# A change to a kernel

A Trainium2 kernel in raw Bass. Each change is traced through the code before it is run; then its result is given, and at the end why.

## The inputs

From the reference program:

~~~python
D_MODEL = 1024
BATCH = 1
SEQ = 256
DEPTH = 2
D_FF = 2816
D_MIX = D_MODEL
POOL_CH = D_MIX // 2
POOL_WINDOWS = (2, 4, 8, 16)
POOL_GROUPS = len(POOL_WINDOWS)
POOL_GC = POOL_CH // POOL_GROUPS
CONV_CH = D_MIX - POOL_CH
CONV_WIDTH = 31
AB_IN = POOL_CH + 2 * CONV_CH
SGU_CH = D_MIX
SGU_HEADS = 8
SGU_HC = SGU_CH // SGU_HEADS
CHUNK = 128
N_EVEN = (DEPTH + 1) // 2
N_ODD = DEPTH // 2
EPS = 1e-6
kernel_name = "hybrid_pool_conv_sgu_macaron"
_drawn_inputs = setup_inputs
def setup_inputs(seed: int = 0) -> dict:
    key = jax.random.key(seed)
    ks = iter(jax.random.split(key, 32))
    def nrm(shape, scale):
        return jax.random.normal(next(ks), shape, jnp.float32) * scale
    def gain(shape):
        return 1.0 + nrm(shape, 0.05)
    return {
        "x": nrm((BATCH, SEQ, D_MODEL), 1.0),
        "ffn1_norm": gain((DEPTH, D_MODEL)),
        "ffn1_w_in": nrm((DEPTH, D_MODEL, 2 * D_FF), D_MODEL ** -0.5),
        "ffn1_w_out": nrm((DEPTH, D_FF, D_MODEL), D_FF ** -0.5),
        "mix_norm": gain((DEPTH, D_MODEL)),
        "ffn2_norm": gain((DEPTH, D_MODEL)),
        "ffn2_w_in": nrm((DEPTH, D_MODEL, 2 * D_FF), D_MODEL ** -0.5),
        "ffn2_w_out": nrm((DEPTH, D_FF, D_MODEL), D_FF ** -0.5),
        "ab_w_in": nrm((N_EVEN, D_MODEL, AB_IN), D_MODEL ** -0.5),
        "pool_w": nrm((N_EVEN, POOL_GROUPS, POOL_GC, POOL_GC), POOL_GC ** -0.5),
        "pool_b": nrm((N_EVEN, POOL_GROUPS, POOL_GC), 0.02),
        "pool_scale": 0.5 + nrm((N_EVEN, POOL_CH), 0.05),
        "conv_w": nrm((N_EVEN, CONV_WIDTH, CONV_CH), CONV_WIDTH ** -0.5),
        "conv_b": nrm((N_EVEN, CONV_CH), 0.02),
        "conv_ln_g": gain((N_EVEN, CONV_CH)),
        "conv_ln_b": nrm((N_EVEN, CONV_CH), 0.02),
        "ab_w_out": nrm((N_EVEN, D_MIX, D_MODEL), D_MIX ** -0.5),
        "sgu_w_in": nrm((N_ODD, D_MODEL, 2 * SGU_CH), D_MODEL ** -0.5),
        "sgu_ln_g": gain((N_ODD, SGU_CH)),
        "sgu_ln_b": nrm((N_ODD, SGU_CH), 0.02),
        "sgu_w": nrm((N_ODD, SGU_HEADS, CHUNK, CHUNK), CHUNK ** -0.5),
        "sgu_b": 1.0 + nrm((N_ODD, SGU_HEADS, CHUNK), 0.05),
        "sgu_w_out": nrm((N_ODD, SGU_CH, D_MODEL), SGU_CH ** -0.5),
        "final_norm": gain((D_MODEL,)),
    }
def setup_inputs(seed=0):
    import zlib
    import numpy as np
    out = dict(_drawn_inputs(seed))
    spreads = {}
    factors = {'pool_b': 7.805,
     'conv_b': 3.172,
     'conv_ln_b': 6.462,
     'sgu_ln_g': 3.727,
     'sgu_ln_b': 8.0,
     'sgu_b': 3.485}
    for name, (base, spread) in spreads.items():
        noise = np.random.default_rng([zlib.crc32(name.encode()), seed]).standard_normal(out[name].shape)
        drawn = base * np.exp(spread * noise) if base else spread * noise
        out[name] = __import__('jax').numpy.asarray(drawn.astype(out[name].dtype))
    for name, factor in factors.items():
        out[name] = (out[name] * factor).astype(out[name].dtype)
    return out
~~~

## The kernel

This version passes the check below. Parts that the changes do not touch are left out, as marked.

~~~python
from contextlib import ExitStack
import concourse.bass as bass
from concourse import mybir
ALU = mybir.AluOpType
ACT = mybir.ActivationFunctionType
F32 = mybir.dt.float32
F32R = mybir.dt.float32r
I32 = mybir.dt.int32
P = 128
EPS = 1e-6
POOL_WINDOWS = (2, 4, 8, 16)
# ... lines 12 to 17 stand in the diff
    return count if i is None else i * per + count
def hybrid_trunk(nc, x, ffn1_norm, ffn1_w_in, ffn1_w_out, mix_norm, ffn2_norm, ffn2_w_in, ffn2_w_out,
                 ab_w_in, pool_w, pool_b, pool_scale, conv_w, conv_b, conv_ln_g, conv_ln_b, ab_w_out,
                 sgu_w_in, sgu_ln_g, sgu_ln_b, sgu_w, sgu_b, sgu_w_out, final_norm, out):
    _, T, D = x.shape
    TT = T // P
    KD = D // P
    FF = ffn1_w_out.shape[1]
    STEPS = FF // WIDTH
    POOL_CH = pool_scale.shape[1]
    CONV_CH = conv_b.shape[1]
    TAPS = conv_w.shape[1]
    CT = CONV_CH // P
# ... lines 31 to 36 left out
    stages = [("ffn", ffn1_w_in[0], ffn1_w_out[0], ffn1_norm[0]), ("mix0", None, None, mix_norm[0]),
              ("ffn", ffn2_w_in[0], ffn2_w_out[0], ffn2_norm[0]),
              ("ffn", ffn1_w_in[1], ffn1_w_out[1], ffn1_norm[1]), ("mix1", None, None, mix_norm[1]),
              ("ffn", ffn2_w_in[1], ffn2_w_out[1], ffn2_norm[1])]
# ... lines 41 to 56 stand in the diff
        if kind == "mix0":
            order += [("pooled", 0), ("pooled", 1), ("pool", 0), ("pool", 1), "var", "spread"]
        if kind == "mix1":
            order += [("spatial_w", 0), ("spatial_w", 1)] + [("spatial", j) for j in range(4)]
    small = {name: n for n, name in enumerate(order)}
    with ExitStack() as ctx:
        def sb(name, shape, dt=F32):
            return ctx.enter_context(nc.sbuf_tensor(name, shape, dt))
        def sem(name):
            return ctx.enter_context(nc.semaphore(name))
        raw = sb("raw", [P, RAW, SLAB])
        w_hi = sb("w_hi", [P, RING, SLAB], F32R)
        w_lo = sb("w_lo", [P, RING, SLAB], F32R)
        xres = sb("xres", [P, TT, D])
        xs = sb("xs", [P, TT, D])
        xn_hi = sb("xn_hi", [P, KD, T], F32R)
        xn_lo = sb("xn_lo", [P, KD, T], F32R)
        act_hi = sb("act_hi", [P, KD, T], F32R)
        act_lo = sb("act_lo", [P, KD, T], F32R)
        sgh = sb("sgh", [P, 2, 2, T])
        gain = sb("gain", [P, 2, D])
        scratch = sb("scratch", [P, 6144])
        ident = sb("ident", [P, P])
# ... lines 80 to 85 left out
        cnt_i = sb("cnt_i", [P, 16], I32)
        share = sb("share", [P, G, 16])
        pool_bias = sb("pool_bias", [P, G])
# ... lines 89 to 100 stand in the diff
        LEAD = TAPS - 1
        o = 0
# ... lines 103 to 110 left out
        conv_in = space(CT * (LEAD + T)).rearrange("p (c t) -> p c t", c=CT)
# ... lines 112 to 121 left out
        DIAGS = 2 * D // P
# ... lines 123 to 136 left out
        raw_landed = [sem(f"raw_landed{i}") for i in range(RAW)]
        hi_half = sem("hi_half")
        lo_half = sem("lo_half")
        hi_split = sem("hi_split")
# ... lines 141 to 146 stand in the diff
        h_done = sem("h_done")
        consts = sem("consts")
# ... lines 149 to 156 left out
        small_full = sem("small_full")
        small_free = sem("small_free")
# ... lines 159 to 180 left out
        scaled = [sem(f"scaled{h}") for h in range(2)]
        out_landed = sem("out_landed")
# ... lines 183 to 193 stand in the diff
                if k == 3:
                    sp.wait_ge(slab_used, base[2])
                sp.dma_start(gain[:, k % 2, :], gains[k].rearrange("(a d) -> a d", a=1).broadcast_to([P, D]))\
                    .then_inc(gain_landed[k % 2], 16)
            def in_view(w):
# ... lines 199 to 222 stand in the diff
                        sp.dma_start(tap_rows, conv_w[0]).then_inc(mix0_landed, 16)
                        rows = [pool_b[0], pool_scale[0].rearrange("(c p) -> c p", p=P),
# ... lines 225 to 227 left out
                        for r, src in enumerate(rows):
                            sp.dma_start(col_rows[r * CT:(r + 1) * CT, :], src).then_inc(mix0_landed, 16)
                    with sp.Fori(1, (STEPS - 3) // 2) as i:
                        turn(i, i)
                    if k == 2:
                        sp.wait_ge(slab_used, base[2])
# ... lines 234 to 237 left out
                        sp.dma_start(scratch[:, 4096:4096 + HEADS * P],
                                     sgu_b[0].rearrange("(a h) s -> a (h s)", a=1).broadcast_to([P, HEADS * P]))\
# ... lines 240 to 268 stand in the diff
                    sp.wait_ge(scaled[h], t + 1)
                    sp.dma_start(out[0, t * P:(t + 1) * P, h * HALF:(h + 1) * HALF],
                                 xs[:, t, h * HALF:(h + 1) * HALF]).then_inc(out_landed, 16)
            sp.wait_ge(out_landed, 16 * 2 * TT)
        @block.gpsimd
        def _(pool):
            pool.memset(minus_half[:, :], -0.5).then_inc(consts, 1)
            pool.memset(ident[:, :], 0.0).then_inc(consts, 1)
# ... lines 277 to 315 left out
            for k in range(len(stages) + 1):
# ... lines 317 to 320 left out
                kind = stages[k][0] if k < len(stages) else None
# ... lines 322 to 328 left out
                    root(0, TT)
        @block.scalar
# ... lines 331 to 337 stand in the diff
                if n == 0:
                    o = SLAB // 2
                    act.activation(w_hi[:, 0, 0:o], raw[:, 0, 0:o], ACT.Copy).then_inc(hi_half, 1)
                act.activation(w_hi[:, n % RING, o:], raw[:, n % RAW, o:], ACT.Copy).then_inc(hi_split, 1)
            def split_to(n):
                nonlocal nxt
                while nxt <= min(n, TOTAL - 1):
                    split(nxt)
                    nxt += 1
            def norm(k, t):
# ... lines 348 to 374 left out
            def gate(n, f, func, i=None, per=2):
                act.wait_ge(slab_used, at(n + 1, RING, i))
# ... lines 377 to 418 stand in the diff
                    act.wait_ge(consts, CONSTS)
                    act.activation(conv_in[:, 0:2, LEAD:], tp[n % 2][:, :].rearrange("p (j t) -> p j t", j=2),
                                   ACT.Copy).then_inc(small_free, 1)
                    split_to(b + 5)
                    def build_taps(lo, hi):
                        for m in range(lo, hi):
# ... lines 425 to 427 left out
                            act.activation(tap_diag(m), ident[:, :], ACT.Copy, scale=taps[:, c, q:q + 1])\
                                .then_inc(tap_built, 1)
                    gate(b + 2, f + 1, ACT.Sigmoid)
# ... lines 431 to 441 stand in the diff
                        n = small[("pooled", j)]
                        act.wait_ge(small_full, n + 1)
                        act.activation(pooled[:, 2 * j:2 * j + 2, :],
                                       tp[n % 2][:, :].rearrange("p (g t) -> p g t", g=2), ACT.Copy)\
                            .then_inc(small_free, 1)
                    build_taps(TAPS, TAPS + 8)
                    for j in range(2):
                        n = small[("pool", j)]
                        act.wait_ge(small_full, n + 1)
# ... lines 451 to 468 left out
                    for c in range(CT):
                        if c < 2:
                            act.wait_ge(yn_ready, 1)
                        else:
                            act.wait_ge(small_free, small["spread"] + 1)
                        act.activation(sq[:, c, :], y[:, c, :], ACT.Silu, bias=cols[:, 4, c:c + 1],
                                       scale=cols[:, 3, c:c + 1]).then_inc(post_ready, 1)
                        if c % 2:
                            act.wait_ge(post_ready, c + 1)
                            act.activation(act_hi[:, 3 + c:5 + c, :], sq[:, c - 1:c + 1, :], ACT.Copy)\
# ... lines 479 to 491 stand in the diff
                        act.wait_ge(slab_used, b + 5 + j)
                        act.activation(uT[:, 2 * j:2 * j + 2, :], bank[:, :, :], ACT.Gelu).then_inc(free, 1)
                        split_to(b + (10, 11, 11, 12)[j])
# ... lines 495 to 503 left out
        def _(dve):
# ... lines 505 to 518 left out
            def split_to(n):
                nonlocal nxt
                while nxt <= min(n, TOTAL - 1):
                    split(nxt)
                    nxt += 1
            def own(instruction):
                nonlocal steps
                steps += 1
                instruction.then_inc(dve_step, 1)
                return steps
# ... lines 529 to 560 left out
            def final(t):
# ... lines 562 to 564 left out
                for h in range(2):
# ... lines 566 to 571 left out
                    dve.scalar_tensor_tensor(out=xh, in0=acc[t][h][:, :], scalar=0.5, in1=xh,
                                             op0=ALU.mult, op1=ALU.add).then_inc(x_ready, 1)
# ... lines 574 to 580 left out
                root_wait(dve.tensor_scalar(ms_eps[:, t:t + 1], ms[:, t, 0:1], ms[:, t, 1:2], EPS,
                                            ALU.add, ALU.add))
# ... lines 583 to 598 stand in the diff
                dve.wait_ge(consts, CONSTS - 1)
                for g, w in enumerate(POOL_WINDOWS):
# ... lines 601 to 606 left out
            for k, (kind, *_) in enumerate(stages):
                b, f, e = base[k], fill0[k], ffn0[k]
                norm(k, 0)
                split_to(b)
                norm(k, 1)
# ... lines 612 to 644 stand in the diff
                        dve.tensor_copy(taps[:, :, :],
                                        tp[n % 2][:, 0:CT * TAPS].rearrange("p (c k) -> p c k", c=CT))\
                            .then_inc(small_free, 1)
                        n = small["columns"]
                        dve.wait_ge(small_full, n + 1)
                        dve.tensor_copy(cols[:, :, :], tp[n % 2][:, 0:5 * CT].rearrange("p (r c) -> p r c", c=CT))\
                            .then_inc(small_free, 1)
# ... lines 652 to 659 stand in the diff
                    last = {}
                    def tap(c):
# ... lines 662 to 674 left out
                    dve.wait_ge(small_free, small[("hidden", k)] + 1)
# ... lines 676 to 682 stand in the diff
                        for c in (0, 2, 1) if q - 5 < TAPS - SHARED else (0, 1):
# ... lines 684 to 713 left out
                    dve.wait_ge(small_full, n + 1)
# ... lines 715 to 718 left out
                    for j in range(2):
                        dve.wait_ge(mix_hi, j + 3)
                        dve.tensor_tensor(act_lo[:, 4 + 2 * j:6 + 2 * j, :], sq[:, 2 * j:2 * j + 2, :],
                                          act_hi[:, 4 + 2 * j:6 + 2 * j, :].bitcast(F32), ALU.subtract)\
# ... lines 723 to 734 stand in the diff
                    dve.wait_ge(dve_step, s)
# ... lines 736 to 740 left out
                    for t in range(TT):
                        dve.wait_ge(dve_step, s - 1 + t)
                        dve.scalar_tensor_tensor(out=xs[:, t, :], in0=xs[:, t, :], scalar=rstd[:, t:t + 1],
                                                 in1=ln_b, op0=ALU.mult, op1=ALU.add).then_inc(v_ready, 1)
# ... lines 745 to 773 left out
        def _(pe):
            def three(dst, s_hi, s_lo, m_hi, m_lo, start, stop):
                pe.matmul(dst, s_hi, m_hi, start=start, stop=False)
                pe.matmul(dst, s_hi, m_lo, start=False, stop=False)
                return pe.matmul(dst, s_lo, m_hi, start=False, stop=stop)
            def slab_ready(n, i=None):
                pe.wait_ge(lo_split, at(n + 1, RING, i))
            def slab_in(n, bank, between=None):
                for j in range(2):
                    if between is not None and j == 1:
                        between()
                    for c in range(KD):
                        o = c * WIDTH + j * P
# ... lines 787 to 803 stand in the diff
                tok = slice(t * P, (t + 1) * P)
                for c in range(2):
                    if between is not None and c == 1:
                        between()
                    for h in range(2):
                        o = slice(c * D + h * HALF, c * D + (h + 1) * HALF)
                        mm = three(acc[t][h][:, :], act_hi[:, tile + c, tok], act_lo[:, tile + c, tok],
# ... lines 811 to 814 left out
            def small_bank(name):
                n = small[name]
                if n >= 2:
                    pe.wait_ge(small_free, n - 1)
                return tp[n % 2]
            def transposes(k, t, halves=(0, 1)):
                for h in halves:
                    bank = small_bank(("norm", k, t, h))
                    pe.wait_ge(xs_ready, 4 * k + 2 * t + h + 1)
                    for c in range(4):
# ... lines 825 to 850 stand in the diff
                for j in range(2):
                    for t in range(TT):
                        o = j * T + t * P
                        mm = pe.transpose(bank[:, o:o + P], sgh[:, 1, t, j * P:(j + 1) * P], ident[:, :])
                mm.then_inc(small_full, 1)
            def open_bank(n, which, f, i=None, per=2):
                bank, free = ((ga, ga_free), (ub, ub_free))[which]
                slab_ready(n, i)
                pe.wait_ge(free, at(f, per, i))
# ... lines 860 to 869 stand in the diff
                        between = half = None
                        if last and t == TT - 1:
                            if k + 1 < len(stages):
                                between = lambda: transposes(k + 1, 0)
                            else:
                                half = half_out
                        mm = slab_out(n, t, tile, start == n, last, between, half)
                        if t == TT - 1:
                            mm.then_inc(slab_used, 1)
                    if t == 0:
                        mm.then_inc(first_out, 1)
# ... lines 881 to 887 left out
            warm_up(WARM_UP)
# ... lines 889 to 919 stand in the diff
                        for c in range(CT):
                            mm = pe.transpose(bank[:, c * TAPS:(c + 1) * TAPS], tap_rows[:, c * P:(c + 1) * P],
                                              ident[0:TAPS, 0:TAPS])
# ... lines 923 to 939 stand in the diff
                            pe.wait_ge(tap_built, m + 1)
                            pe.matmul(ga[:, 0, :] if c == CT - 1 else ub[:, 1, :], tap_diag(m),
                                      conv_in[:, c, q:q + T], start=m in (0, TAPS),
                                      stop=q == TAPS - 1).then_inc(tap_used, 1)
                    pe.wait_ge(ub_free, f + 2)
                    pe.wait_ge(ga_free, f + 3)
                    convolve(0, DIAGS)
                    pe.wait_ge(window_done, 2)
                    pe.wait_ge(ub_free, f + 3)
                    for j in range(2):
                        bank = small_bank(("pooled", j))
# ... lines 951 to 976 left out
                    bank = small_bank("var")
                    for t in range(TT):
                        for c in range(CT):
                            if t == 0 and c % 2 == 0:
                                pe.wait_ge(sq_ready, c // 2 + 1)
                            mm = pe.matmul(bank[:, t:t + 1], sq[:, c, t * P:(t + 1) * P], avg[:, 0:1],
                                           start=c == 0, stop=c == CT - 1)
                    mm.then_inc(small_full, 1)
                    def spread():
                        bank = small_bank("spread")
                        pe.wait_ge(diag_ready, TT)
                        pe.matmul(bank[:, 0:T], ones[:, :], diag, start=True, stop=True).then_inc(small_full, 1)
                    slab_ready(b + 7)
                    pe.wait_ge(mix_ready, 2)
                    slab_out(b + 7, 0, 2, False, False, spread)
# ... lines 992 to 1005 stand in the diff
                        bank = small_bank(("spatial_w", j))
                        pe.wait_ge(mask_ready, 1)
                        for a in range(4):
                            mm = pe.transpose(bank[:, a * P:(a + 1) * P], spatial_w[:, 4 * j + a, :], ident[:, :])
                        mm.then_inc(small_full, 1)
                    full_in(b + 6, 0, f + 3)
                    def spatial(j):
                        bank = small_bank(("spatial", j))
                        pe.wait_ge(small_free, small[("spatial_w", 1)] + 1)
# ... lines 1015 to 1032 left out
def kernel(**inputs):
# ... lines 1034 to 1039 left out
    for name in _INS:
        a = _np.ascontiguousarray(inputs[name])
        arrays[f"in_{name}_dram"] = a
        args.append(nc.dram_tensor(f"in_{name}_dram", a.shape, _mybir.dt.from_np(a.dtype), kind="ExternalInput").ap())
    for i, (shape, dtype) in enumerate(_OUTS):
        dt = _mybir.dt.from_np(_np.dtype(dtype))
        args.append(nc.dram_tensor(f"out_{i}_dram", shape, dt, kind="ExternalOutput").ap())
# ... lines 1047 to 1050 left out
~~~

## The check

Each version is built for the chip and then run in the instruction-level simulator with its race detector on. The run must end, and the outputs must be finite and agree with the reference within bounds. A version can fail by a data race, a semaphore race, a deadlock, NaN or inf, wrong values, a read of memory that it has not written, or a refusal by the build. The simulator fills memory that was never written with NaN and refuses most reads of bytes that still belong to an earlier tile.

## Change 1, to the kernel above

~~~diff
--- before.py
+++ after.py
@@ -12,6 +12,7 @@
 WARM_UP = 14
 SLAB = 2048
 WIDTH = 256
+WIDE = 512
 RAW = 3
 RING = 6
 def at(count, per, i):
@@ -41,16 +42,20 @@
     gains = [s[3] for s in stages] + [final_norm]
     slabs_of = {"ffn": FFN_SLABS, "mix0": MIX0_SLABS, "mix1": MIX1_SLABS}
     banks_of = {"ffn": STEPS, "mix0": 4, "mix1": 4}
-    base, fill0, ffn0 = [0], [0], [0]
+    units_of = {"ffn": STEPS, "mix0": 2, "mix1": 2}
+    gated_of = {"ffn": 2 * STEPS, "mix0": 2, "mix1": 0}
+    base, fill0, ffn0, unit0, gated0 = [0], [0], [0], [0], [0]
     for kind, *_ in stages:
         base.append(base[-1] + slabs_of[kind])
         fill0.append(fill0[-1] + banks_of[kind])
         ffn0.append(ffn0[-1] + (STEPS if kind == "ffn" else 0))
+        unit0.append(unit0[-1] + units_of[kind])
+        gated0.append(gated0[-1] + gated_of[kind])
     TOTAL = base[-1]
     order = []
     for k, (kind, *_) in enumerate(stages):
         order += [("norm", k, t, h) for t in range(TT) for h in range(2)]
-        if kind != "mix1":
+        if kind == "mix0":
             order += [("hidden", k)]
         if k == 0:
             order += ["taps", "columns"]
@@ -89,12 +94,13 @@
         warm = sb("warm", [P, 1])
         taps = sb("taps", [P, CT, TAPS])
         cols = sb("cols", [P, 5, CT])
-        stats = sb("stats", [P, TT, 4, 6])
+        stats = sb("stats", [P, TT, 2, 6])
         mv = sb("mv", [P, TT, 2])
         ROOTS = 2 * (len(stages) + 1) + 2
         CONSTS = 11
         ga = ctx.enter_context(nc.psum_tensor("ga", [P, 2, T], F32))
         ub = ctx.enter_context(nc.psum_tensor("ub", [P, 2, T], F32))
+        row = [b[:, :, :].rearrange("p a b -> p (a b)") for b in (ga, ub)]
         acc = [[ctx.enter_context(nc.psum_tensor(f"acc{t}{h}", [P, HALF], F32)) for h in range(2)]
                for t in range(TT)]
         tp = [ctx.enter_context(nc.psum_tensor(f"tp{b}", [P, 512], F32)) for b in range(2)]
@@ -141,6 +147,9 @@
         lo_split = sem("lo_split")
         slab_used = sem("slab_used")
         first_out = sem("first_out")
+        first_rows = sem("first_rows")
+        gated = sem("gated")
+        hidden_full = sem("hidden_full")
         ga_free = sem("ga_free")
         ub_free = sem("ub_free")
         h_hi_done = sem("h_hi_done")
@@ -183,11 +192,27 @@
         block = ctx.enter_context(nc.Block())
         @block.sync
         def _(sp):
-            def load(n, src, i=None):
+            def load(n, dst, src, i=None):
                 if n >= RAW or i is not None:
                     sp.wait_ge(lo_split, at(n - RAW + 1, RING, i))
-                sp.dma_start(raw[:, n % RAW, :].rearrange("p (c n) -> p c n", n=src.shape[-1]), src)\
-                    .then_inc(raw_landed[n % RAW], 16)
+                for a in range(2):
+                    sp.dma_start(dst(raw[:, n % RAW, :])[a], src[a]).then_inc(raw_landed[n % RAW], 16)
+            def whole(slab, width):
+                both = slab.rearrange("p (c n) -> p c n", n=width)
+                k = SLAB // width // 2
+                return both[:, 0:k], both[:, k:2 * k]
+            def load_in(n, w, o, i=None):
+                src = in_view(w)[:, :, o:o + WIDTH]
+                load(n, lambda slab: whole(slab, WIDTH), (src[:, 0:KD // 2], src[:, KD // 2:]), i)
+            def load_out(n, w, c, i=None):
+                src = out_view(w)[:, c, :]
+                load(n, lambda slab: whole(slab, D), (src[:, 0:1], src[:, 1:2]), i)
+            def load_rows(n, w, half, o, i=None):
+                src = in_view(w)[:, 4 * half:4 * half + 4]
+                def columns(slab):
+                    both = slab.rearrange("p (c n) -> p c n", n=WIDE)
+                    return both[:, :, 0:WIDTH], both[:, :, WIDTH:]
+                load(n, columns, [src[:, :, c] for c in o], i)
             def gain_load(k):
                 if k >= 2:
                     sp.wait_ge(xs_ready, 4 * (k - 1))
@@ -199,24 +224,27 @@
                 return w.rearrange("(c p) n -> p c n", p=P)
             def out_view(w):
                 return w.rearrange("(c p) n -> p c n", p=P)
+            def pair(o, other, i=None):
+                if i is None:
+                    return slice(o, o + WIDTH), slice(o + other, o + other + WIDTH)
+                return bass.ds(i * (2 * WIDTH) + o, WIDTH), bass.ds(i * (2 * WIDTH) + (o + other), WIDTH)
             sp.dma_start(xres[:, 0, :], x[0, 0:P, :]).then_inc(x_landed[0], 16)
             for k, (kind, w_in, w_out, _) in enumerate(stages):
                 b = base[k]
                 if kind == "ffn":
-                    wi, wo = in_view(w_in), out_view(w_out)
                     if k == 0:
                         gain_load(0)
-                    load(b, wi[:, :, 0:WIDTH])
+                    load_rows(b, w_in, 0, pair(0, FF))
                     if k == 0:
                         for t in range(1, TT):
                             sp.dma_start(xres[:, t, :], x[0, t * P:(t + 1) * P, :]).then_inc(x_landed[t], 16)
-                    load(b + 1, wi[:, :, FF:FF + WIDTH])
+                    load_rows(b + 1, w_in, 1, pair(0, FF))
                     def turn(i, run):
                         for j in range(2):
                             n, s = b + 2 + 3 * j, 1 + j
-                            load(n, wi[:, :, bass.ds(i * (2 * WIDTH) + s * WIDTH, WIDTH)], run)
-                            load(n + 1, wi[:, :, bass.ds(i * (2 * WIDTH) + (FF + s * WIDTH), WIDTH)], run)
-                            load(n + 2, wo[:, bass.ds(i * 4 + 2 * (s - 1), 2), :], run)
+                            for a in range(2):
+                                load_rows(n + a, w_in, a, pair(s * WIDTH, FF, i), run)
+                            load_out(n + 2, w_out, bass.ds(i * 4 + 2 * (s - 1), 2), run)
                     turn(0, None)
                     if k == 0:
                         sp.dma_start(pw, pool_w[0].rearrange("g c d -> c g d")).then_inc(mix0_landed, 16)
@@ -240,29 +268,33 @@
                             .then_inc(mix1_landed, 16)
                     n = b + 2 + 3 * (STEPS - 3)
                     for s in (STEPS - 2, STEPS - 1):
-                        load(n, wi[:, :, s * WIDTH:(s + 1) * WIDTH])
-                        load(n + 1, wi[:, :, FF + s * WIDTH:FF + (s + 1) * WIDTH])
+                        for a in range(2):
+                            load_rows(n + a, w_in, a, pair(s * WIDTH, FF))
                         n += 2
                     for s in range(STEPS - 3, STEPS):
-                        load(n, wo[:, 2 * s:2 * s + 2, :])
+                        load_out(n, w_out, slice(2 * s, 2 * s + 2))
                         n += 1
                 elif kind == "mix0":
-                    wi, wo = in_view(ab_w_in[0]), out_view(ab_w_out[0])
                     gate, a = POOL_CH + CONV_CH, POOL_CH
-                    for j, c in enumerate((gate, a, gate + WIDTH, a + WIDTH, 0, WIDTH)):
-                        load(b + j, wi[:, :, c:c + WIDTH])
+                    for j in range(2):
+                        load_rows(b + j, ab_w_in[0], j, pair(gate, a - gate))
+                    for j, c in enumerate((gate + WIDTH, a + WIDTH)):
+                        load_in(b + 2 + j, ab_w_in[0], c)
+                    for j in range(2):
+                        load_rows(b + 4 + j, ab_w_in[0], j, pair(0, WIDTH))
                     for j in range(4):
-                        load(b + 6 + j, wo[:, 2 * j:2 * j + 2, :])
+                        load_out(b + 6 + j, ab_w_out[0], slice(2 * j, 2 * j + 2))
                 else:
-                    wi, wo = in_view(sgu_w_in[0]), out_view(sgu_w_out[0])
-                    for j in range(8):
-                        c = (D + j * WIDTH) if j < 4 else (j - 4) * WIDTH
-                        load(b + j, wi[:, :, c:c + WIDTH])
+                    for j in range(2):
+                        for a in range(2):
+                            load_rows(b + 2 * j + a, sgu_w_in[0], a, pair(D + j * WIDE, WIDTH))
+                    for j in range(4):
+                        load_in(b + 4 + j, sgu_w_in[0], j * WIDTH)
                     sp.wait_ge(slab_used, b)
                     sp.dma_start(spatial_w, sgu_w[0].rearrange("h s t -> s h t"))\
                         .then_inc(spatial_landed, 16)
                     for j in range(4):
-                        load(b + 8 + j, wo[:, 2 * j:2 * j + 2, :])
+                        load_out(b + 8 + j, sgu_w_out[0], slice(2 * j, 2 * j + 2))
                 gain_load(k + 1)
             for t in range(TT):
                 for h in range(2):
@@ -331,7 +363,7 @@
         def _(act):
             nxt = 0
             def split(n, i=None):
-                act.wait_ge(raw_landed[n % RAW], at(16 * (n // RAW + 1), 16 * RING // RAW, i))
+                act.wait_ge(raw_landed[n % RAW], at(32 * (n // RAW + 1), 32 * RING // RAW, i))
                 if n >= RING:
                     act.wait_ge(slab_used, at(n - RING + 1, RING, i))
                 o = 0
@@ -377,42 +409,53 @@
                 if f:
                     act.wait_ge(ub_free, at(f, per, i))
                 act.activation(sgh[:, 0, :, :], ga[:, :, :], func).then_inc(ga_free, 1)
-            def product_hi(slot, f, i=None):
-                act.wait_ge(ub_free, at(f + 1, 2, i))
-                act.activation(act_hi[:, 2 * slot:2 * slot + 2, :], sgh[:, 1, :, :], ACT.Copy)\
-                    .then_inc(h_hi_done, 1)
+            def gate_rows(t, n, r, f, func, i=None, per=2):
+                if t == 0:
+                    act.wait_ge(first_rows, at(r + 1, per, i))
+                else:
+                    act.wait_ge(slab_used, at(n + 2, RING, i))
+                if f:
+                    act.wait_ge((ga_free, ub_free)[t], at(f, per, i))
+                act.activation(sgh[:, 0, t, :], row[t][:, 0:WIDTH], func).then_inc(gated, 1)
+            def hidden_hi(slot, bank, e, i=None):
+                act.wait_ge(hidden_full, at(e + 1, 2, i))
+                act.activation(act_hi[:, 2 * slot:2 * slot + 2, :], tp[bank][:, :].rearrange("p (j t) -> p j t", j=2),
+                               ACT.Copy).then_inc(h_hi_done, 1)
             for k, (kind, *_) in enumerate(stages):
                 b, f = base[k], fill0[k]
                 norm(k, 0)
                 split_to(b)
                 norm(k, 1)
                 split_to(b + 3)
+                r, e = unit0[k], ffn0[k]
                 if kind == "ffn":
-                    gate(b, f, ACT.Silu)
+                    gate_rows(0, b, r, f, ACT.Silu)
                     split_to(b + 5)
-                    n = small[("hidden", k)]
-                    act.wait_ge(small_full, n + 1)
-                    act.activation(act_hi[:, 0:2, :], tp[n % 2][:, :].rearrange("p (j t) -> p j t", j=2), ACT.Copy)\
-                        .then_inc(h_hi_done, 1)
+                    gate_rows(1, b, r, f, ACT.Silu)
                     split_to(b + 7)
                     with act.Fori(0, (STEPS - 3) // 2) as i:
                         for j in range(2):
                             n, s = b + 2 + 3 * j, 1 + j
-                            gate(n, f + s, ACT.Silu, i)
+                            gate_rows(0, n, r + s, f + s, ACT.Silu, i)
+                            hidden_hi(j, j, e + j, i)
                             split(n + 6, i)
-                            product_hi(s % 2, f + s, i)
+                            gate_rows(1, n, r + s, f + s, ACT.Silu, i)
                             split(n + 7, i)
                             split(n + 8, i)
                     nxt += 3 * (STEPS - 3)
                     n = b + 2 + 3 * (STEPS - 3)
                     for s in (STEPS - 2, STEPS - 1):
-                        gate(n, f + s, ACT.Silu)
+                        gate_rows(0, n, r + s, f + s, ACT.Silu)
+                        hidden_hi((s - 1) % 2, (s - 1) % 2, e + s - 1)
                         split_to(n + 6)
-                        product_hi(1 if s == STEPS - 2 else 2, f + s)
+                        gate_rows(1, n, r + s, f + s, ACT.Silu)
+                        if s == STEPS - 1:
+                            hidden_hi(2, 0, e + s)
                         split_to(n + 7)
                         n += 2
                 elif kind == "mix0":
-                    gate(b, f, ACT.Sigmoid)
+                    gate_rows(0, b, r, f, ACT.Sigmoid)
+                    gate_rows(1, b, r, f, ACT.Sigmoid)
                     split_to(b + 4)
                     n = small[("hidden", k)]
                     act.wait_ge(small_full, n + 1)
@@ -431,11 +474,13 @@
                     act.wait_ge(cols_ready, 1)
                     build_taps(0, DIAGS)
                     split_to(b + 6)
-                    for j, (bank, free) in enumerate(((ga, ga_free), (ub, ub_free))):
-                        act.wait_ge(slab_used, b + 5 + j)
-                        act.activation(u[:, :, j * WIDTH:(j + 1) * WIDTH], bank[:, :, :], ACT.Copy)\
-                            .then_inc(free, 1)
-                        split_to(b + 7 + j)
+                    for t in range(TT):
+                        if t == 0:
+                            act.wait_ge(first_rows, r + 2)
+                        else:
+                            act.wait_ge(slab_used, b + 6)
+                        act.activation(u[:, t, :], row[t], ACT.Copy).then_inc((ga_free, ub_free)[t], 1)
+                        split_to(b + 7 + t)
                     act.activation(warm[:, :], ident[:, 0:1], ACT.Silu)
                     build_taps(DIAGS, TAPS)
                     for j in range(2):
@@ -479,13 +524,16 @@
                                 .then_inc(mix_hi, 1)
                     split_to(b + 11)
                 else:
-                    for j in range(4):
-                        bank, free = ((ga, ga_free), (ub, ub_free))[j % 2]
-                        act.wait_ge(slab_used, b + j + 1)
-                        act.wait_ge(small_full, small[("norm", k, 1, 1)] + 1)
-                        act.activation(xs[:, :, j * WIDTH:(j + 1) * WIDTH], bank[:, :, :], ACT.Gelu)\
-                            .then_inc(free, 1)
-                        split_to(b + (4, 7, 8, 9)[j])
+                    for j in range(2):
+                        for t in range(TT):
+                            if t == 0:
+                                act.wait_ge(first_rows, r + j + 1)
+                            else:
+                                act.wait_ge(slab_used, b + 2 * j + 2)
+                            act.wait_ge(small_full, small[("norm", k, 1, 1)] + 1)
+                            act.activation(xs[:, t, j * WIDE:(j + 1) * WIDE], row[t], ACT.Gelu)\
+                                .then_inc((ga_free, ub_free)[t], 1)
+                            split_to(b + (4, 7, 8, 9)[2 * j + t])
                     act.wait_ge(mix1_landed, 16 * 3)
                     for j in range(4):
                         bank, free = ((ga, ga_free), (ub, ub_free))[j % 2]
@@ -583,16 +631,20 @@
                 dve.wait_ge(gained, 2 * t + 1)
                 dve.tensor_scalar(xs[:, t, 0:HALF], xs[:, t, 0:HALF], rstd[:, t:t + 1], None, ALU.mult)\
                     .then_inc(scaled[0], 1)
-            def product(n, f, e=0, i=None, out=None):
-                if e:
-                    dve.wait_ge(h_done, at(e, 2, i))
-                dve.wait_ge(slab_used, at(n + 1, RING, i))
-                dve.wait_ge(ga_free, at(f + 1, 2, i))
-                dve.tensor_tensor(sgh[:, 1, :, :] if out is None else out, ub[:, :, :], sgh[:, 0, :, :],
-                                  ALU.mult).then_inc(ub_free, 1)
-            def product_lo(slot, e, i=None):
+            def product(n, f, out):
+                dve.wait_ge(slab_used, n + 1)
+                dve.wait_ge(ga_free, f + 1)
+                dve.tensor_tensor(out, ub[:, :, :], sgh[:, 0, :, :], ALU.mult).then_inc(ub_free, 1)
+            def product_rows(t, g, e=0, i=None):
+                if e and t == 0:
+                    dve.wait_ge(hidden_full, at(e, 2, i))
+                dve.wait_ge(gated, at(g + t + 1, 4, i))
+                dve.tensor_tensor(sgh[:, 1, t, :], row[t][:, WIDTH:WIDE], sgh[:, 0, t, :], ALU.mult)\
+                    .then_inc((ga_free, ub_free)[t], 1)
+            def hidden_lo(slot, bank, e, i=None):
                 dve.wait_ge(h_hi_done, at(e + 1, 2, i))
-                dve.tensor_tensor(act_lo[:, 2 * slot:2 * slot + 2, :], sgh[:, 1, :, :],
+                dve.tensor_tensor(act_lo[:, 2 * slot:2 * slot + 2, :],
+                                  tp[bank][:, :].rearrange("p (j t) -> p j t", j=2),
                                   act_hi[:, 2 * slot:2 * slot + 2, :].bitcast(F32), ALU.subtract)\
                     .then_inc(h_done, 1)
             def shares():
@@ -612,33 +664,22 @@
                 split_to(b + 3)
                 if k == 0:
                     shares()
+                g = gated0[k]
                 if kind == "ffn":
-                    split_to(b + 4)
-                    product(b + 1, f, e)
+                    product_rows(0, g, e)
                     split_to(b + 5)
-                    n = small[("hidden", k)]
-                    dve.wait_ge(h_hi_done, e + 1)
-                    dve.tensor_tensor(act_lo[:, 0:2, :], tp[n % 2][:, :].rearrange("p (j t) -> p j t", j=2),
-                                      act_hi[:, 0:2, :].bitcast(F32), ALU.subtract).then_inc(h_done, 1)
-                    dve.wait_ge(h_done, e + 1)
-                    dve.engine_nop().then_inc(small_free, 1)
+                    product_rows(1, g)
                     split_to(b + 7)
                     with dve.Fori(0, (STEPS - 3) // 2) as i:
                         for j in range(2):
                             n, s = b + 2 + 3 * j, 1 + j
+                            product_rows(0, g + 2 * s, e + s, i)
+                            hidden_lo(j, j, e + j, i)
                             split(n + 6, i)
-                            product(n + 1, f + s, e + s, i)
-                            product_lo(s % 2, e + s, i)
+                            product_rows(1, g + 2 * s, e + s, i)
                             split(n + 7, i)
                             split(n + 8, i)
                     nxt += 3 * (STEPS - 3)
-                    n = b + 2 + 3 * (STEPS - 3)
-                    for s in (STEPS - 2, STEPS - 1):
-                        split_to(n + 6)
-                        product(n + 1, f + s, e + s)
-                        product_lo(1 if s == STEPS - 2 else 2, e + s)
-                        split_to(n + 7)
-                        n += 2
                     if k == 0:
                         n = small["taps"]
                         dve.wait_ge(small_full, n + 1)
@@ -652,8 +693,19 @@
                         dve.wait_ge(small_free, n + 1)
                         dve.tensor_tensor(pool_bias[:, :], cols[:, 0, :], cols[:, 1, :], ALU.mult)\
                             .then_inc(cols_ready, 1)
+                    n = b + 2 + 3 * (STEPS - 3)
+                    for s in (STEPS - 2, STEPS - 1):
+                        product_rows(0, g + 2 * s, e + s)
+                        hidden_lo((s - 1) % 2, (s - 1) % 2, e + s - 1)
+                        split_to(n + 6)
+                        product_rows(1, g + 2 * s)
+                        if s == STEPS - 1:
+                            hidden_lo(2, 0, e + s)
+                        split_to(n + 7)
+                        n += 2
                 elif kind == "mix0":
-                    product(b + 1, f, e)
+                    product_rows(0, g, e)
+                    product_rows(1, g)
                     split_to(b + 4)
                     added = 0
                     done = {c: 0 for c in range(CT - 1)}
@@ -676,7 +728,7 @@
                     for q in range(5):
                         tap(0)
                         tap(1)
-                    product(b + 3, f + 1, out=conv_in[:, 2:4, LEAD:])
+                    product(b + 3, f + 1, conv_in[:, 2:4, LEAD:])
                     split_to(b + 5)
                     dve.wait_ge(ub_free, f + 2)
                     for q in range(5, TAPS):
@@ -723,12 +775,11 @@
                             .then_inc(mix_ready, 1)
                     split_to(b + 11)
                 else:
-                    for j in range(4):
-                        free = (ga_free, ub_free)[j % 2]
-                        dve.wait_ge(free, f + j // 2 + 1)
+                    for j in range(2):
                         for t in range(TT):
-                            s = own(dve.bn_stats(stats[:, t, j, :], xs[:, t, j * WIDTH:(j + 1) * WIDTH]))
-                        split_to(b + (4, 7, 8, 8)[j])
+                            dve.wait_ge((ga_free, ub_free)[t], f + j + 1)
+                            s = own(dve.bn_stats(stats[:, t, j, :], xs[:, t, j * WIDE:(j + 1) * WIDE]))
+                            split_to(b + (4, 7, 8, 8)[2 * j + t])
                     dve.wait_ge(dve_step, s)
                     for t in range(TT):
                         s = own(dve.bn_aggr(mv[:, t, :], stats[:, t, :, :].rearrange("p a b -> p (a b)")))
@@ -787,17 +838,17 @@
                         mm = three(bank[:, j, :], w_hi[:, n % RING, o:o + P], w_lo[:, n % RING, o:o + P],
                                    xn_hi[:, c, :], xn_lo[:, c, :], c == 0, c == KD - 1)
                 return mm
-            def slab_in_rows(n, bank, t, fresh=None, between=None):
+            def rows_in(n, t, half, fresh=None, between=None):
                 tok = slice(t * P, (t + 1) * P)
-                for c in range(KD):
-                    if n == 0 and t == 0 and c == KD // 2:
+                if fresh is not None:
+                    pe.wait_ge(small_free, fresh + half + 1)
+                for a in range(4):
+                    if n == 0 and t == 0 and a == 2:
                         slab_ready(0)
-                    if fresh is not None and c % 4 == 0:
-                        pe.wait_ge(small_free, fresh + c // 4 + 1)
-                    if between is not None and c in between:
-                        between[c]()
-                    o = slice(c * WIDTH, (c + 1) * WIDTH)
-                    mm = three(bank[:, t, :], xn_hi[:, c, tok], xn_lo[:, c, tok], w_hi[:, n % RING, o],
+                    if between is not None and a in between:
+                        between[a]()
+                    c, o = 4 * half + a, slice(a * WIDE, (a + 1) * WIDE)
+                    mm = three(row[t], xn_hi[:, c, tok], xn_lo[:, c, tok], w_hi[:, n % RING, o],
                                w_lo[:, n % RING, o], c == 0, c == KD - 1)
                 return mm
             def slab_out(n, t, tile, start, stop, between=None, half=None):
@@ -825,26 +876,42 @@
                         o = h * HALF + c * P
                         mm = pe.transpose(bank[:, c * P:(c + 1) * P], xs[:, t, o:o + P], ident[:, :])
                     mm.then_inc(small_full, 1)
-            def first_pair(k, f):
+            def first_unit(k, f):
                 b = base[k]
-                pairs = [(t, a) for t in range(TT) for a in range(2)]
+                fresh = [small[("norm", k, t, 0)] for t in range(TT)]
+                late = {2: lambda: transposes(k, 1, (0,)), 3: lambda: transposes(k, 1, (1,))}
+                if f:
+                    pe.wait_ge(ga_free, f)
+                if b:
+                    slab_ready(b)
+                else:
+                    pe.wait_ge(lo_half, 1)
+                rows_in(b, 0, 0, fresh[0], late if k == 0 else None)
                 if k == 0:
-                    pairs.sort(key=lambda p: p[1])
-                for t, a in pairs:
-                    bank, free = ((ga, ga_free), (ub, ub_free))[a]
-                    if t == 0:
-                        if f:
-                            pe.wait_ge(free, f)
-                        if b + a:
-                            slab_ready(b + a)
-                        else:
-                            pe.wait_ge(lo_half, 1)
-                    between = None
-                    if (t, a) == (0, 0 if k == 0 else 1):
-                        between = {KD // 2: lambda: transposes(k, 1, (0,)), KD - 1: lambda: transposes(k, 1, (1,))}
-                    mm = slab_in_rows(b + a, bank, t, small[("norm", k, t, 0)] if a == 0 else None, between)
-                    if t == TT - 1:
-                        mm.then_inc(slab_used, 1)
+                    rows_in(b, 1, 0, fresh[1]).then_inc(slab_used, 1)
+                slab_ready(b + 1)
+                rows_in(b + 1, 0, 1, fresh[0], None if k == 0 else late).then_inc(first_rows, 1)
+                if k:
+                    pe.wait_ge(ub_free, f)
+                    rows_in(b, 1, 0, fresh[1]).then_inc(slab_used, 1)
+                rows_in(b + 1, 1, 1, fresh[1]).then_inc(slab_used, 1)
+            def unit(n, f, i=None, between=None):
+                slab_ready(n, i)
+                pe.wait_ge(ga_free, at(f, 2, i))
+                rows_in(n, 0, 0)
+                slab_ready(n + 1, i)
+                rows_in(n + 1, 0, 1).then_inc(first_rows, 1)
+                pe.wait_ge(ub_free, at(f, 2, i))
+                if between is not None:
+                    between()
+                rows_in(n, 1, 0).then_inc(slab_used, 1)
+                rows_in(n + 1, 1, 1).then_inc(slab_used, 1)
+            def turned(bank):
+                for j in range(2):
+                    for t in range(TT):
+                        o = j * T + t * P
+                        mm = pe.transpose(bank[:, o:o + P], sgh[:, 1, t, j * P:(j + 1) * P], ident[:, :])
+                mm.then_inc(hidden_full, 1)
             def hidden(k, f):
                 bank = small_bank(("hidden", k))
                 pe.wait_ge(ub_free, f + 1)
@@ -860,10 +927,12 @@
                 return bank
             def full_in(n, which, f, i=None, per=2):
                 slab_in(n, open_bank(n, which, f, i, per)).then_inc(slab_used, 1)
-            def tail(k, slabs, ready, start=None):
+            def tail(k, slabs, ready, start=None, late=None):
                 for t in range(TT):
                     for a, (n, tile) in enumerate(slabs):
                         last = a == len(slabs) - 1
+                        if t == 0 and a == 1 and late is not None:
+                            late()
                         if t == 0:
                             slab_ready(n)
                             ready(a)
@@ -889,31 +958,22 @@
             for k, (kind, *_) in enumerate(stages):
                 b, f, e = base[k], fill0[k], ffn0[k]
                 if kind == "ffn":
-                    first_pair(k, f)
+                    first_unit(k, f)
                     def step_out(n, slot, done, start, i=None):
                         slab_ready(n, i)
                         pe.wait_ge(h_done, at(done, 2, i))
                         for t in range(TT):
                             mm = slab_out(n, t, 2 * slot, start, False)
                         mm.then_inc(slab_used, 1)
-                    full_in(b + 2, 0, f + 1)
-                    hidden(k, f)
-                    full_in(b + 3, 1, f + 1)
-                    step_out(b + 4, 0, e + 1, True)
-                    full_in(b + 5, 0, f + 2)
-                    full_in(b + 6, 1, f + 2)
-                    step_out(b + 7, 1, e + 2, False)
+                    def step(j, start, i=None):
+                        n = b + 2 + 3 * j
+                        unit(n, f + 1 + j, i, lambda: turned(tp[j]))
+                        step_out(n + 2, j, e + 1 + j, start, i)
+                    step(0, True)
+                    step(1, False)
                     with pe.Fori(1, (STEPS - 3) // 2) as i:
-                        for j in range(2):
-                            n, s = b + 2 + 3 * j, 1 + j
-                            full_in(n, 0, f + s, i)
-                            full_in(n + 1, 1, f + s, i)
-                            step_out(n + 2, (s - 1) % 2, e + s, False, i)
-                    n = b + 2 + 3 * (STEPS - 3)
-                    for s in (STEPS - 2, STEPS - 1):
-                        full_in(n, 0, f + s)
-                        full_in(n + 1, 1, f + s)
-                        n += 2
+                        step(0, False, i)
+                        step(1, False, i)
                     if k == 0:
                         pe.wait_ge(mix0_landed, 16 * 7)
                         bank = small_bank("taps")
@@ -923,17 +983,25 @@
                         mm.then_inc(small_full, 1)
                         pe.transpose(small_bank("columns")[:, 0:5 * CT], col_rows, ident[0:5 * CT, 0:5 * CT])\
                             .then_inc(small_full, 1)
+                    def turned_late(s):
+                        if k == 0 and s == STEPS - 2:
+                            pe.wait_ge(small_free, small["columns"] + 1)
+                        turned(tp[(s - 1) % 2])
+                    n = b + 2 + 3 * (STEPS - 3)
+                    for s in (STEPS - 2, STEPS - 1):
+                        unit(n, f + s, None, lambda: turned_late(s))
+                        n += 2
+                    def last_turned():
+                        pe.wait_ge(ga_free, f + STEPS)
+                        pe.wait_ge(ub_free, f + STEPS)
+                        turned(tp[0])
                     tail(k, [(n + a, 2 * a) for a in range(3)],
-                         lambda a: pe.wait_ge(h_done, e + STEPS - 2 + a))
+                         lambda a: pe.wait_ge(h_done, e + STEPS - 2 + a), None, last_turned)
                 elif kind == "mix0":
-                    first_pair(k, f)
+                    first_unit(k, f)
                     slab_in(b + 2, open_bank(b + 2, 0, f + 1), lambda: hidden(k, f)).then_inc(slab_used, 1)
                     full_in(b + 3, 1, f + 1)
-                    for a in range(2):
-                        bank = open_bank(b + 4 + a, a, f + 2)
-                        for t in range(TT):
-                            mm = slab_in_rows(b + 4 + a, bank, t)
-                        mm.then_inc(slab_used, 1)
+                    unit(b + 4, f + 2)
                     def convolve(lo, hi):
                         for m in range(lo, hi):
                             c, q = pe_taps[m]
@@ -992,14 +1060,8 @@
                     slab_out(b + 7, 1, 2, False, False).then_inc(slab_used, 1)
                     tail(k, [(b + 8, 4), (b + 9, 6)], lambda a: pe.wait_ge(mix_ready, 3 + a))
                 else:
-                    first_pair(k, f)
-                    for j in range(2, 4):
-                        bank, free = ((ga, ga_free), (ub, ub_free))[j % 2]
-                        slab_ready(b + j)
-                        pe.wait_ge(free, f + 1)
-                        for t in range(TT):
-                            mm = slab_in_rows(b + j, bank, t)
-                        mm.then_inc(slab_used, 1)
+                    first_unit(k, f)
+                    unit(b + 2, f + 1)
                     full_in(b + 4, 0, f + 2)
                     full_in(b + 5, 1, f + 2)
                     for j in range(2):
~~~

### Trace

Step 1. Hunks in order.
- Constant `WIDE = 512`.
- Bookkeeping: `unit0` and `gated0` are added, and `order` keeps "hidden" for mix0 only.
- `stats` becomes [P, TT, 2, 6]. `row` is a flat [P, 512] view of `ga` and `ub`. Semaphores `first_rows`, `gated` and `hidden_full` are added.
- sync: each slab arrives by two DMAs on one `raw_landed`. FFN `w_in` slabs, mix0 slabs b, b+1, b+4 and b+5, and gate-side mix1 slabs hold 4 row blocks by 512 columns.
- ACT: `split` waits in multiples of 32. `gate_rows` and `hidden_hi` replace `gate` and `product_hi` in the FFN; the `u` copy and Gelu go per token tile.
- DVE: `product_rows` and `hidden_lo` are added, the taps copies come before the last two steps, and bn_stats takes 512 columns.
- PE: `rows_in`, `first_unit`, `unit`, `turned` and `last_turned` touch `ga`, `ub` and `tp`.

Step 2. Do the loads place the right columns? `load_rows` takes `in_view(w)[:, 4 * half:4 * half + 4]`, and `columns` splits each 512 into 0:256 and 256:512. Two [P,4,256] destinations match two [P,4,256] sources. In mix0 `pair(gate, a - gate)` is 1024:1280 and 512:768, gate first. `load_out` yields [P,1,1024] twice; `load_in` yields [P,4,256] twice. `turn` column offsets are i*512 + s*256, as before. The shapes agree.

Step 3. Can `raw_landed` be met by half a slab? A slot gains 32 per slab. Slab n is not loaded until `lo_split` shows slab n-3 split, so only one slab's two DMAs are in flight on a semaphore. ACT waits 32*(n//3+1), and 64 per loop trip; RING/RAW is 2, so this agrees. The DMA page of the Trainium skill warns about sharing a semaphore between transfers, but only the full sum of both is awaited here. DVE's own split waits are left out and no verdict is drawn from them.

Step 4. Is `rows_in` a correct matmul chain? Slab n+half holds row blocks 4*half..4*half+3, and the product takes `xn_hi[:, c, tok]` with c = 4*half + a. `start` is c==0 in half 0, `stop` is c==7 in half 1. The output is 512 fp32, exactly one bank; ga holds tile 0 and ub tile 1. The PSUM page of the Trainium skill says `first_mm` clears only its own bank and quadrants, so open groups in ga and ub do not disturb one another. For slab 0 the first half of the split covers a = 0, 1, and `if n == 0 and t == 0 and a == 2` waits for the rest.

Step 5. Can `first_unit` deadlock? At k=0, slab 0's half, then transposes(0,1) at a=2 and 3, come before `slab_ready(1)`, which DVE reaches only after `norm(0,1)`. That order is sound. At k≥1, `slab_ready(b + 1)` precedes the late transposes, while the stage prologue does only `split_to(b)` before `norm(k,1)`. An FFN ends with `split_to(n + 7)` = base+28+7, the next base+2; mix0 ends with `split_to(b + 11)`, next base+1. The end of mix1 is partly left out. The old `first_pair` also awaited slab b+1 before those transposes, so no new dependence is added there. `small_free` waits are fresh+half+1, up to the fourth norm bank.

Step 6. FFN counts, k=0. PE step s: `first_rows` reaches s+1, which `gate_rows(0)` awaits as r+s+1. `gated` reaches 2s+1 then 2s+2; `product_rows` waits g+2s+t+1. `ga_free` and `ub_free` each reach s+1. Trip i=0, j=0 (s=1): ga_free≥1, rows, ub_free≥1, `turned(tp[0])`, hidden_full=1. Trip i=2, j=1 (s=6): per 2 gives ga_free≥6, hidden_full=6, gated≥13. s=10: hidden_full=10, then `last_turned` makes 11. `ffn0` grows by 11, `gated0` by 22, `unit0` by 11. All match.

Step 7. Is `sgh[:, 1]` safe? Written by `product_rows`, read by `turned`. Before reading, `unit` has waited ga_free and ub_free ≥ f+s, so both tiles of step s-1 are written. Before rewriting, `product_rows(0)` waits hidden_full ≥ e+s; tile 1 follows it on the same queue. `sgh[:, 0, t]` is rewritten only after `(ga_free, ub_free)[t]`, raised by its reader.

Step 8. Is the `tp` bank free whenever `turned` writes? First use follows `fresh[1]` with half 1, so all norm banks are read out. Afterwards `step_out` waits h_done for the same tp before its next use two steps on. Taps and columns take tp[0] and tp[1] (indices 4 and 5) after the i=3 trip, when h_done ≥ 8 has been awaited; `small_bank` alone would not show this. `turned_late(9)` waits `small["columns"] + 1` = 6, and step 10 follows. `last_turned` writes tp[0] after the tail's a=0 wait h_done ≥ e+9. The next `transposes(k + 1, 0)` comes at t=1, after t=0 waited h_done ≥ e+11.

Step 9. Is act slot reuse ordered? Steps 8, 9, 10 take slots 0, 1, 2. hidden_full for step 8 follows step 6's `step_out` on PE, and the TensorE page of the Trainium skill states that matmuls complete in program order. The low half waits `h_hi_done` before reading tp and act_hi, which also separates ACT and DVE on that bank.

Step 10. Can the three engines wait in a ring? ACT: gate 0, hidden_hi(s-1), split(n+6), gate 1. split(n+6) needs slab n used, raised by `rows_in(n, 1, 0)` after `turned`, which needs product 1 of s-1, already past on DVE. DVE's product 0 waits the same `turned`. At s=10 `hidden_hi(2)` waits `last_turned`, which needs both products of step 10, slab b+30 and h_done e+9; all precede it. `split_to(n + 7)` comes after, and the tail needs nothing beyond slab b+32, split at s=9. No ring closes.

Step 11. mix0. `product_rows` raises ga_free and ub_free to f+1. `open_bank(b + 2, 0, f + 1)` waits ga_free, then `hidden` waits ub_free, so its reads of `sgh[:, 1]` are covered. `gate` gives ga_free f+2, `product` ub_free f+2, and `unit(b + 4, f + 2)` waits both. The `u` copies raise f+3; `convolve` waits ga_free f+3, then ub_free f+3 after DIAGS. `u[:, t, :]` gets 512 columns, channels 0:512 in order.

Step 12. mix1. Gelu writes `xs[:, t, j*512:...]` after small_full of norm(k,1,1), so the transposes have read xs. `unit(b + 2, f + 1)` waits ACT's increments, and `full_in(b + 4, 0, f + 2)` agrees with two fills per bank. Slabs b+2 and b+3 are split by the end of the prologue. bn_stats waits its own tile's free count, and `bn_aggr` reads 2*6 values, all written. The Trainium skill does not state a bn_stats width limit; 512 wide remains a small open point.

Step 13. Operand legality: `product_rows` and `hidden_lo` each take one PSUM and one SBUF input, within the VectorE rule; ACT reads PSUM into SBUF. PSUM tensors stay at eight banks.

Step 14. No fault follows from the printed lines. The riskiest new access is `turned` writing tp outside the `small_free` protocol. It is closed by `step_out`'s `pe.wait_ge(h_done, at(done, 2, i))`, by `turned_late`'s columns wait and by the tail's h_done waits. The residual risks are unseen lines and the wider bn_stats. The forecast is that the version should pass.

Verdict before the run: it passes the check (chance of passing: 82 in 100).

### Result

The version passed the check. It also gave the right result on a Trainium2 chip.

## Why change 1 passed

A near version failed with a data race:

~~~text
PsumBankConflict: PSUM bank conflict (core 0): PE WRITE(tp1) and the earlier Activation READ(tp1) both use PSUM bank 7, partitions 0-31, and nothing orders them: the earlier instruction is Activation instruction #74 and engine PE is only synchronized with Activation instructions through #71.
Prior Instruction I-906 : ACT Activation wait:S[hidden_full]>=10 out=[dt.float32r@act_hi_set+512:[[2048, 128], [1, 512]]] in=[dt.float32@tp1_set:[[512, 128], [1, 512]], 0, 1, 0] func=ActivationFunctionType.Copy  update:S[h_hi_done]++1
[cut]
~~~

From that version to this one:

~~~diff
--- before.py
+++ after.py
@@ -681,14 +681,4 @@
                             split(n + 8, i)
                     nxt += 3 * (STEPS - 3)
-                    n = b + 2 + 3 * (STEPS - 3)
-                    for s in (STEPS - 2, STEPS - 1):
-                        product_rows(0, g + 2 * s, e + s)
-                        hidden_lo((s - 1) % 2, (s - 1) % 2, e + s - 1)
-                        split_to(n + 6)
-                        product_rows(1, g + 2 * s)
-                        if s == STEPS - 1:
-                            hidden_lo(2, 0, e + s)
-                        split_to(n + 7)
-                        n += 2
                     if k == 0:
                         n = small["taps"]
@@ -704,4 +694,14 @@
                         dve.tensor_tensor(pool_bias[:, :], cols[:, 0, :], cols[:, 1, :], ALU.mult)\
                             .then_inc(cols_ready, 1)
+                    n = b + 2 + 3 * (STEPS - 3)
+                    for s in (STEPS - 2, STEPS - 1):
+                        product_rows(0, g + 2 * s, e + s)
+                        hidden_lo((s - 1) % 2, (s - 1) % 2, e + s - 1)
+                        split_to(n + 6)
+                        product_rows(1, g + 2 * s)
+                        if s == STEPS - 1:
+                            hidden_lo(2, 0, e + s)
+                        split_to(n + 7)
+                        n += 2
                 elif kind == "mix0":
                     product_rows(0, g, e)
@@ -975,12 +975,4 @@
                         step(0, False, i)
                         step(1, False, i)
-                    n = b + 2 + 3 * (STEPS - 3)
-                    for s in (STEPS - 2, STEPS - 1):
-                        unit(n, f + s, None, lambda: turned(tp[(s - 1) % 2]))
-                        n += 2
-                    def last_turned():
-                        pe.wait_ge(ga_free, f + STEPS)
-                        pe.wait_ge(ub_free, f + STEPS)
-                        turned(tp[0])
                     if k == 0:
                         pe.wait_ge(mix0_landed, 16 * 7)
@@ -992,4 +984,16 @@
                         pe.transpose(small_bank("columns")[:, 0:5 * CT], col_rows, ident[0:5 * CT, 0:5 * CT])\
                             .then_inc(small_full, 1)
+                    def turned_late(s):
+                        if k == 0 and s == STEPS - 2:
+                            pe.wait_ge(small_free, small["columns"] + 1)
+                        turned(tp[(s - 1) % 2])
+                    n = b + 2 + 3 * (STEPS - 3)
+                    for s in (STEPS - 2, STEPS - 1):
+                        unit(n, f + s, None, lambda: turned_late(s))
+                        n += 2
+                    def last_turned():
+                        pe.wait_ge(ga_free, f + STEPS)
+                        pe.wait_ge(ub_free, f + STEPS)
+                        turned(tp[0])
                     tail(k, [(n + a, 2 * a) for a in range(3)],
                          lambda a: pe.wait_ge(h_done, e + STEPS - 2 + a), None, last_turned)
~~~

The easiest place to break is the reuse of `tp`. In the FFN, `hidden_hi` and `hidden_lo` read `tp` and signal `h_hi_done` and `h_done`; they never raise `small_free`. So `small_bank`, which waits `small_free` only for earlier small transposes, cannot protect a hidden still in that bank.

Here "taps" (index 4, tp[0]) and "columns" (index 5, tp[1]) follow the loop. Its last trip, i=3, ends with `step_out` awaiting `h_done` 7 and then 8. That covers the last hidden read from each bank, and ACT's read comes before DVE's through `h_hi_done`. Then `pe.wait_ge(small_free, small["columns"] + 1)` (6) keeps `turned_late(9)` from overwriting banks whose copies are pending. DVE makes those copies before its last two steps, so that wait can be met.

In the near version both transposes came after units 9 and 10. Unit 10's `turned` filled tp1 and raised `hidden_full` to 10. I-906 waits for exactly that and reads tp1. A PE write to tp1 followed with no `h_done` wait; the message does not print its instruction, but in the code the "columns" transpose is the only write to tp1 between unit 10's `turned` and the tail's `h_done` waits. The deciding rule, in the message and the PSUM page alike, is that two engines' accesses to one bank and quadrant must be ordered.

The trace in hindsight. The forecast was right. Step 8 decided it: it saw that "`small_bank` alone would not show this" and closed the risk with `h_done` ≥ 8 and the `small_free` wait of 6; the near version's message confirms that hazard. Step 10 never set the new wait of 6 against DVE's moved copies; the printed order closes that. Step 5 left the end of mix1 open and step 3 DVE's split waits, both on left-out lines. The pass settles step 12's doubt about `bn_stats` over 512 columns, on the chip too.

To carry over. When a PSUM bank pair serves two protocols with different release semaphores, check at each switch that the new writer has waited on the release the last reader really raises, and that the reader's engine can reach that release before the wait.
